# A change to a kernel

A Trainium2 kernel in raw Bass. Each change is traced through the code before it is run; then its result is given, and at the end why.

## The inputs

From the reference program:

~~~python
D_MODEL = 1024
BATCH = 1
SEQ = 512
DEPTH = 2
HEAD_DIM = 64
D_CONV = 512
D_LRU = 512
N_CONV_GROUPS = D_CONV // HEAD_DIM
N_LRU_HEADS = D_LRU // HEAD_DIM
D_MIX = D_CONV + D_LRU
D_IN = 3 * D_CONV + 2 * D_LRU
CONV_A_WIDTH = 3
CONV_B_WIDTH = 4
LRU_C = 8.0
D_FF = 3072
N_EXPERTS = 8
TOP_K = 2
D_FF_EXPERT = 3584
MOE_BLOCK = 128
N_DENSE = (DEPTH + 1) // 2
N_MOE = DEPTH // 2
EPS = 1e-6
kernel_name = "hymba_conv_rglru_moe_trunk"
_drawn_inputs = setup_inputs
def setup_inputs(seed: int = 0) -> dict:
    key = jax.random.key(seed)
    ks = jax.random.split(key, 24)
    f32 = jnp.float32
    def nrm(k, shape, fan_in):
        return jax.random.normal(k, shape, f32) * (fan_in ** -0.5)
    def gain(k, shape):
        return 1.0 + 0.05 * jax.random.normal(k, shape, f32)
    def small(k, shape):
        return 0.02 * jax.random.normal(k, shape, f32)
    u = jax.random.uniform(ks[10], (DEPTH, D_LRU), f32, 0.9, 0.999)
    s_root = u ** (1.0 / LRU_C)
    lam = jnp.log(s_root) - jnp.log1p(-s_root)
    return {
        "x": jax.random.normal(ks[0], (BATCH, SEQ, D_MODEL), f32),
        "norm_mix_g": gain(ks[1], (DEPTH, D_MODEL)),
        "w_in": nrm(ks[2], (DEPTH, D_MODEL, D_IN), D_MODEL),
        "conv_a_w": nrm(ks[3], (DEPTH, CONV_A_WIDTH, D_CONV), CONV_A_WIDTH),
        "conv_a_b": small(ks[4], (DEPTH, D_CONV)),
        "conv_b_w": nrm(ks[5], (DEPTH, CONV_B_WIDTH, D_LRU), CONV_B_WIDTH),
        "conv_b_b": small(ks[6], (DEPTH, D_LRU)),
        "lru_w_r": nrm(ks[7], (DEPTH, N_LRU_HEADS, HEAD_DIM, HEAD_DIM), HEAD_DIM),
        "lru_b_r": small(ks[8], (DEPTH, D_LRU)),
        "lru_w_i": nrm(ks[9], (DEPTH, N_LRU_HEADS, HEAD_DIM, HEAD_DIM), HEAD_DIM),
        "lru_b_i": small(ks[11], (DEPTH, D_LRU)),
        "lru_lambda": lam,
        "mix_out_g": gain(ks[12], (DEPTH, D_MIX)),
        "w_out": nrm(ks[13], (DEPTH, D_MIX, D_MODEL), D_MIX),
        "norm_ffn_g": gain(ks[14], (DEPTH, D_MODEL)),
        "ffn_w1": nrm(ks[15], (N_DENSE, D_MODEL, D_FF), D_MODEL),
        "ffn_w3": nrm(ks[16], (N_DENSE, D_MODEL, D_FF), D_MODEL),
        "ffn_w2": nrm(ks[17], (N_DENSE, D_FF, D_MODEL), D_FF),
        "router_w": nrm(ks[18], (N_MOE, D_MODEL, N_EXPERTS), D_MODEL),
        "expert_w1": nrm(ks[19], (N_MOE, N_EXPERTS, D_MODEL, D_FF_EXPERT), D_MODEL),
        "expert_w3": nrm(ks[20], (N_MOE, N_EXPERTS, D_MODEL, D_FF_EXPERT), D_MODEL),
        "expert_w2": nrm(ks[21], (N_MOE, N_EXPERTS, D_FF_EXPERT, D_MODEL), D_FF_EXPERT),
        "final_g": gain(ks[22], (D_MODEL,)),
    }
def setup_inputs(seed=0):
    import zlib
    import numpy as np
    out = dict(_drawn_inputs(seed))
    spreads = {}
    factors = {'lru_b_r': 4.31, 'lru_b_i': 5.647}
    for name, (base, spread) in spreads.items():
        noise = np.random.default_rng([zlib.crc32(name.encode()), seed]).standard_normal(out[name].shape)
        drawn = base * np.exp(spread * noise) if base else spread * noise
        out[name] = __import__('jax').numpy.asarray(drawn.astype(out[name].dtype))
    for name, factor in factors.items():
        out[name] = (out[name] * factor).astype(out[name].dtype)
    return out
~~~

## The kernel

This version passes the check below. Parts that the changes do not touch are left out, as marked.

~~~python
from contextlib import ExitStack
import concourse.bass as bass
from concourse import mybir
P = 128
F32 = mybir.dt.float32
F32R = mybir.dt.float32r
U32 = mybir.dt.uint32
I32 = mybir.dt.int32
ALU = mybir.AluOpType
ACT = mybir.ActivationFunctionType
AX = mybir.AxisListType.X
D = 1024
T = 512
KD = D // P
TB = T // P
# ... lines 16 to 18 left out
E = 8
EPS = 1e-6
RAW, CONV = 3, 6
UNIT = 2048
MIX_UNITS = 14
# ... lines 24 to 27 left out
WIN = 176
EXT = WIN - P
MID = 152
WIDE = "wide"
GROUP = 512
GROUPS = 3584 // GROUP
UNITS = 6 * GROUPS
LEAD = 5
MORE = (2 * T - 1) // WIN
DEEP = (T - 1) // WIN
VIS = E + MORE + 1
F0 = 2
FFN_BASE = MIX_UNITS
MIX1_BASE = FFN_BASE + 2 * 3 * FFN_G
MOE_BASE = MIX1_BASE + MIX_UNITS
MOE_F = F0 + 2 * 2 * FFN_G
# ... lines 44 to 48 left out
def build_program(nc, x, norm_mix_g, w_in, conv_a_w, conv_a_b, conv_b_w, conv_b_b, lru_w_r, lru_b_r,
                  lru_w_i, lru_b_i, lru_lambda, mix_out_g, w_out, norm_ffn_g, ffn_w1, ffn_w3, ffn_w2,
                  router_w, expert_w1, expert_w3, expert_w2, final_g, out):
    with ExitStack() as ctx:
        def sb(name, shape, dt):
            return ctx.enter_context(nc.sbuf_tensor(name, shape, dt))
        def sem(name):
            return ctx.enter_context(nc.semaphore(name))
        raw = sb("raw", [P, RAW, UNIT], F32)
# ... lines 58 to 60 left out
        RES = sb("RES", [P, TB, D], F32)
        OV = sb("OV", [P, 8192], F32)
# ... lines 63 to 72 left out
        gates = sb("gates", [P, 2, TB], F32)
        addr = sb("addr", [P, 2, TB], U32)
        tok = sb("tok", [P, TB], U32)
        lists = sb("lists", [P, 2, VIS], U32)
# ... lines 77 to 82 stand in the diff
        xc = OV[:, 4096:5120].rearrange("p (c n) -> p c n", c=2)
        sq = OV[:, 5632:6656].rearrange("p (c n) -> p c n", c=2)
        tT, tq, tS, tu = (OV[:, 5120 + 512 * i:5632 + 512 * i] for i in range(4))
        BD = OV[:, 7168:8192].rearrange("p (g j n) -> p g j n", g=2, j=JT)
        xt = OV[:, 0:2048].rearrange("p (b n) -> p b n", b=2)
        x4 = OV[:, 0:4096].rearrange("p (b n) -> p b n", b=TB)
        xa = OV[:, 5120:7168].rearrange("p (b n) -> p b n", b=2)
        junk = OV[:, 2048:4096].rearrange("p (b n) -> p b n", b=2)
        gB = OV[:, 4096:5120]
# ... lines 92 to 97 stand in the diff
        gath = OV[:, 2560:4608].rearrange("p (b n) -> p b n", b=2)
        yt = OV[:, 4608:6656].rearrange("p (b n) -> p b n", b=2)
        c1c = OV[:, 0:2048].rearrange("p (b n) -> p b n", b=2)
# ... lines 101 to 106 stand in the diff
        eio = r3[15]
        vec = rt[14]
        m1, i1, m2, i2, gd, zero8 = (vec[:, a:b] for a, b in ((0, 4), (4, 8), (8, 12), (12, 16), (16, 20), (24, 32)))
        extra, cum, cumx, cbase = (rt[12][:, 8 * i:8 * i + 8] for i in range(4))
# ... lines 111 to 119 left out
        y_rows = nc.dram_tensor("y_rows", [VIS * WIN, D], F32)
        l_rows = nc.dram_tensor("l_rows", [WIN * VIS, 1], U32)
        names = """near_sel near_pos last_wout last_add last_ss last_xt last_T last_hi last_lo small_ok x0 x1 x2 x3 raw00 raw01 raw10 raw11 raw20 raw21 prm_in bd_in gB0_in gB_in gF_in rw_in
          const_ok bd_zero step prm_T prm_ok lam_exp sp_ok rw_hi rw_ok warm_up
          ss_done mean_done rs_done xt_done xT_done xhi_done xlo_done x_stored
          hi_done lo_done z_done xc_ready gr_used gc_used xa_used gate_done tr_done ti_done T_done S_done
          yout_done sq_done stat_done rt_done yn_done yhi_done ylo_done wout_done res_done
          w1_done w3_done w2_done c1_done s1_done sl_done c3_done s3_done hm_done hh_done hl_done
# ... lines 128 to 134 stand in the diff
        win_v = [lanes(w_in[l]) for l in range(LAYERS)]
        wout_v = [lanes(w_out[l]) for l in range(LAYERS)]
# ... lines 137 to 166 left out
        def mix_gate(eng, l, i):
            if i >= CONV:
                eng.wait_ge(s["z_done"], 10 * l + i - CONV + 1)
            elif l > 0:
                for n in ("w1_done", "w3_done", "w2_done"):
                    eng.wait_ge(s[n], MOE_F)
        def group_gate(eng, part, f, df):
            eng.wait_ge(s[("w1_done", "w3_done", "w2_done")[part]], df + (f - 2))
        def unit_free(eng, du, n):
# ... lines 176 to 182 stand in the diff
                with eng.Else():
                    visit(v, None)
        def further_windows(eng, visit, *args):
            eng.wait_ge(s["table_ok"], 1)
# ... lines 187 to 195 stand in the diff
            def load(u0, du, src, parts):
                for h in range(2):
                    if not (isinstance(du, int) and u0 + du < RAW):
                        sp.wait_ge(s["lo_done"], du * 2 + (2 * (u0 - RAW) + h + 1))
                    sp.dma_start(raw[:, u0 % RAW, half(h)].rearrange("p (a b) -> p a b", a=parts // 2),
                                 src[:, h * parts // 2:(h + 1) * parts // 2, :]).then_inc(s[f"raw{u0 % RAW}{h}"], 16)
            for b in range(TB):
                sp.dma_start(RES[:, b, :], x[0, b * P:(b + 1) * P, :]).then_inc(s[f"x{b}"], 16)
                if b == 1:
                    sp.dma_start(gB, norm_mix_g[0].partition_broadcast(P)).then_inc(s["gB0_in"], 16)
# ... lines 206 to 219 left out
            def expert(i, e):
                def up_units(v, n0, g, du):
                    for q in range(2):
                        load(MOE_BASE + n0 + q, du,
                             v[:, bass.ds(e, 1), 4 * q:4 * q + 4, bass.ds(g * GROUP, GROUP)]
                             .rearrange("p e k n -> p (e k) n"), 4)
                def down_units(n0, g, du):
                    for q in range(2):
                        load(MOE_BASE + n0 + q, du,
                             e2_v[:, bass.ds(e, 1), bass.ds(g * 4 + 2 * q, 2), :]
                             .rearrange("p e k n -> p (e k) n"), 2)
                up_units(e1_v, 0, 0, i * UNITS)
                up_units(e3_v, 2, 0, i * UNITS)
                with sp.Fori(1, GROUPS) as g:
                    up_units(e1_v, -2, g, i * UNITS + g * 6)
                    up_units(e3_v, 0, g, i * UNITS + g * 6)
                    down_units(2, g - 1, i * UNITS + g * 6)
                down_units(UNITS - 2, GROUPS - 1, i * UNITS)
            mixer_units(0)
            with sp.Fori(0, 2) as h:
                with sp.Fori(0, FFN_G) as g:
# ... lines 241 to 260 stand in the diff
            sp.wait_ge(s["out_done"], 16 * TB)
        @block.scalar
        def _(act):
            act.wait_ge(s["small_ok"], 3)
            act.activation(warm, mhalf, ACT.Square).then_inc(s["warm_up"], 1)
            for n in ("c1_done", "sl_done", "c3_done", "hh_done"):
                act.sem_inc(s[n], F0)
            act.sem_inc(s["a_free"], 1)
            def split(u0, du, q, halves=(0, 1)):
                r = u0 % RAW
                for h in halves:
                    act.wait_ge(s[f"raw{r}{h}"], q * 16 + 16 * (u0 // RAW + 1))
                    act.activation(whi[:, u0 % CONV, half(h)], raw[:, r, half(h)],
                                   ACT.Copy).then_inc(s["hi_done"], 1)
# ... lines 275 to 277 left out
            def squares(n, scratch):
                if n >= 2:
                    act.wait_ge(s["ss_done"], n - 1)
                act.activation(scratch, RES[:, n % TB, :], ACT.Square,
                               accum_out=SM[:, n:n + 1]).then_inc(s["ss_done"], 1)
# ... lines 283 to 431 left out
            def m_split(i, g, *ns, halves=(0, 1)):
                du = i * UNITS + g * 6
                for n in ns:
                    unit_free(act, du, n)
                    split(MOE_BASE + n, du, i * (UNITS // RAW) + g * 2, halves)
# ... lines 437 to 443 left out
            def low_columns(i, g, u, part, pairs=(0, 1)):
                for p in pairs:
                    if p == 0:
                        act.wait_ge(s["up_half"], i * (2 * GROUPS) + g * 2 + (part + 1))
                    else:
                        act.wait_ge(s["unit_used"], i * UNITS + g * 6 + (CONV + u))
                    act.activation(low[:, pair(p), :], PS[:, pair(p), WIN:2 * WIN],
                                   ACT.Copy).then_inc(s[("w1_low", "w3_low")[part]], 1)
# ... lines 452 to 455 left out
            def heavy_hi(i, g, used=0):
                act.wait_ge(s["h_done"], i * GROUPS + g + (used + 1))
# ... lines 458 to 464 stand in the diff
                with act.Fori(1, GROUPS - 1) as g:
                    silu(i, g, 0)
                    m_split(i, g, 3, 4, 5, 6)
                    hidden_hi(i, g, 2)
# ... lines 469 to 479 stand in the diff
                low_columns(i, g, 0, 0, (0,))
                m_split(i, g, 4, halves=(1,))
# ... lines 482 to 490 stand in the diff
                m_split(i, 0, 6, 7)
                low_columns(i, 0, 4, 1)
                m_split(i, 0, 8)
# ... lines 494 to 500 stand in the diff
                ext = c is not None
                if ext:
                    heavy(i)
                else:
                    light(i)
                x_split(i + 1)
                x_split_ext(i + 1)
                m_split(i, GROUPS - 1, 7, 8, 9, 10)
                act.wait_ge(s["unit_used"], i * UNITS + (CONV + UNITS))
                act.wait_ge(s["y_stored"], i * 32 + 16)
                if ext:
                    act.activation(yt[0:EXT, 1, :].rearrange("p (a n) -> p a n", a=2), PS[64:64 + EXT, 6:8, :],
                                   ACT.Copy).then_inc(s["y_part"], 1)
                else:
# ... lines 515 to 520 stand in the diff
                else:
# ... lines 522 to 528 left out
                if l == 0:
                    act.wait_ge(s["rw_in"], 16)
                    act.activation(RW[:, :, 0:E], praw, ACT.Copy).then_inc(s["rw_hi"], 1)
# ... lines 532 to 555 left out
            act.activation(gates[:, 1, :], gd, ACT.Exp).then_inc(s["gate_exp"], 1)
# ... lines 557 to 560 left out
            for t in range(4):
# ... lines 562 to 571 stand in the diff
                dve.sem_inc(s[n], F0)
            for n in ("h_done", "hid_ok"):
                dve.sem_inc(s[n], 1)
            steps = [0]
            def step(ins):
                steps[0] += 1
                ins.then_inc(s["step"], 1)
                dve.wait_ge(s["step"], steps[0])
            def split(u0, du, halves=(0, 1)):
                w = u0 % CONV
                for h in halves:
                    dve.wait_ge(s["hi_done"], du * 2 + (2 * u0 + h + 1))
                    dve.tensor_tensor(wlo[:, w, half(h)], raw[:, u0 % RAW, half(h)], whi[:, w, half(h)].bitcast(F32),
                                      ALU.subtract).then_inc(s["lo_done"], 1)
# ... lines 586 to 592 left out
            def x_lo(n):
# ... lines 594 to 607 left out
                cols = slice(b * P, (b + 1) * P)
# ... lines 609 to 809 left out
            def m_split(i, g, *ns, halves=(0, 1)):
                du = i * UNITS + g * 6
                for n in ns:
                    unit_free(dve, du, n)
                    split(MOE_BASE + n, du, halves)
            def gated(i, g, n):
                t = i * GROUPS + g
                dve.wait_ge(s["unit_used"], i * UNITS + g * 6 + (CONV + n))
                dve.wait_ge(s["a_free"], t + 2)
                dve.tensor_tensor(hM, PS[:, 2, :], sA, ALU.mult).then_inc(s["h_done"], 1)
            def hidden_lo(i, g, bk):
                dve.wait_ge(s["hid_hi"], i * GROUPS + g + 1)
                dve.tensor_tensor(hidL, PS[:, bk, :], hidH.bitcast(F32), ALU.subtract).then_inc(s["hid_ok"], 1)
            def heavy_sum(i, g, part, pairs=(0, 1)):
                for p in pairs:
                    dve.wait_ge(s[("w1_low", "w3_low")[part]], i * (2 * GROUPS) + g * 2 + (p + 1))
                    dve.tensor_tensor((up1, hv)[part][:, pair(p), :], PS[:, pair(p), 0:WIN], low[:, pair(p), :],
                                      ALU.add).then_inc(s[("w1_sum", "w3_sum")[part]], 1)
                if part:
                    dve.wait_ge(s["w3_sum"], i * (2 * GROUPS) + g * 2 + 2)
                    dve.wait_ge(s["w1_silu"], i * (2 * GROUPS) + g * 2 + 2)
                    dve.tensor_tensor(hv, hv, up1, ALU.mult).then_inc(s["h_done"], 1)
            def heavy_lo(i, g, used=0):
                dve.wait_ge(s["hid_hi"], i * GROUPS + g + used)
# ... lines 834 to 858 stand in the diff
                heavy_sum(i, g, 0, (0,))
# ... lines 860 to 878 stand in the diff
                if ext:
                    heavy(i)
                else:
                    light(i)
                x_split(i + 1)
                x_split_ext(i + 1)
                m_split(i, GROUPS - 1, 7, 8, 9, 10)
                dve.wait_ge(s["y_part"], i + 1)
                if ext:
                    dve.tensor_tensor(yt[0:EXT, 1, :].rearrange("p (a n) -> p a n", a=2), PS[0:EXT, 6:8, :],
                                      yt[0:EXT, 1, :].rearrange("p (a n) -> p a n", a=2),
# ... lines 890 to 895 stand in the diff
                dve.wait_ge(s["lam_exp"], 1)
# ... lines 897 to 946 left out
            def every(v):
                return v.unsqueeze(1).broadcast_to([P, TB, E])
            L = PS[:, 2, 0:TB * E].rearrange("p (b e) -> p b e", b=TB)
# ... lines 950 to 955 stand in the diff
                    dve.tensor_tensor(gd, m2, m1, ALU.subtract).then_inc(s["gd_ok"], 1)
                step(dve.tensor_tensor(eq, v, each(m), ALU.is_equal))
                step(dve.scalar_tensor_tensor(eq, eio, -float(E), eq, ALU.add, ALU.mult))
# ... lines 959 to 963 left out
            dve.tensor_scalar(near, above, 2.0, None, ALU.is_lt).then_inc(s["near_sel"], 1)
# ... lines 965 to 973 left out
            dve.tensor_copy(idx[0:WIN - P, 1:2], PS[0:WIN - P, 3, 1:2]).then_inc(s["idx_ok"], 1)
# ... lines 975 to 996 left out
            count = pos[:, 32:40]
# ... lines 998 to 1011 left out
            step(dve.tensor_copy(ev[:, 7:8], cum[:, E - 1:E]))
            if MORE + 1 < 7:
                step(dve.memset(ev[:, MORE + 1:7], 0.0))
# ... lines 1015 to 1023 stand in the diff
            for d in range(2, DEEP + 1):
                step(dve.scalar_tensor_tensor(wn, rank, float(WIN * d), wn, ALU.is_ge, ALU.add))
            step(dve.tensor_tensor(ad, wn, every(cbase), ALU.add))
# ... lines 1027 to 1030 left out
            for n, k in enumerate((k1, k2)):
                step(dve.tensor_tensor(eq, ad, k, ALU.mult))
                step(dve.tensor_reduce((i1, i2)[n], eq, AX, ALU.add))
                ins = dve.tensor_copy(addr[:, n, :], (i1, i2)[n])
# ... lines 1035 to 1060 stand in the diff
            mean(4 * TB + 3)
            finish(2)
            finish(3)
        @block.gpsimd
        def _(pool):
            def rsqrt(n):
                pool.wait_ge(s["mean_done"], n + 1)
                pool.tensor_tensor(SM[:, 40 + n:41 + n], SM[:, 20 + n:21 + n], mhalf, ALU.pow).then_inc(s["rs_done"], 1)
# ... lines 1069 to 1090 left out
            made(pool.affine_select(out=ident[:, :], in_=ident[:, :], compare_op=ALU.not_equal, fill=1.0, base=0,
                                    pattern=[[-1, P]], channel_multiplier=1))
            made(pool.affine_select(out=tri[:, :], in_=tri[:, :], compare_op=ALU.is_gt, fill=0.0, base=0,
                                    pattern=[[1, P]], channel_multiplier=-1))
            pool.wait_ge(s["bd_zero"], k[0])
            made(pool.memset(groups[0:64, 0:64], 1.0 / 64))
            pool.wait_ge(s["bd_zero"], k[0])
# ... lines 1098 to 1103 stand in the diff
            gate_weights(0)
            pool.wait_ge(s["yout_done"], 6)
# ... lines 1106 to 1109 left out
            pool.memset(gath[:, 0, :], 0.0).then_inc(s["list_zero"], 1)
            pool.wait_ge(s["list_zero"], 1)
            y_v = y_rows[:, :].rearrange("(s v) n -> s v n", v=VIS)
            l_v = l_rows[:, :].rearrange("(s v) one -> s (v one)", v=VIS)
            blocks = ((0, P), (P, WIN))
            zeros = gath[:, 0:1, :]
# ... lines 1116 to 1123 stand in the diff
            gain(2, norm_mix_g[1])
            pool.wait_ge(s["gate_done"], 4)
            gate_weights(1)
            pool.wait_ge(s["y_stored"], 16)
            pool.wait_ge(s["list_out"], n_zero)
            pool.sem_inc(s["zero_out"], 1)
# ... lines 1130 to 1136 left out
            pool.iota(eio, pattern=[[0, TB], [1, E]], base=0, channel_multiplier=0,
                      allow_small_or_imprecise_dtypes=True).then_inc(s["const_ok"], 1)
            pool.iota(slots, pattern=[[1, WIN]], base=0, channel_multiplier=0,
                      allow_small_or_imprecise_dtypes=True).then_inc(s["const_ok"], 1)
            pool.iota(tokf, pattern=[[P, TB]], base=0, channel_multiplier=1,
                      allow_small_or_imprecise_dtypes=True).then_inc(s["const_ok"], 1)
# ... lines 1143 to 1150 left out
            def held(semaphore, value):
                pool.wait_ge(semaphore, value)
                pool.sem_inc(s["turns"], 1)
# ... lines 1154 to 1163 left out
            def visit(i):
                gather(i + 1)
                held(s["y_evac"], i * 2 + 6)
                for n, (a, b) in enumerate(blocks):
                    pool.dma_start(y_v[a:b, bass.ds(i, 1), :].rearrange("s v n -> s (v n)"),
                                   yt[0:b - a, n, :]).then_inc(s["y_stored"], 16)
                held(s["y_stored"], i * 32 + 48)
                held(s["gath_in"], i * 32 + 64)
# ... lines 1172 to 1174 left out
            for n in range(2):
                for b in range(TB):
                    pool.indirect_dma_start(l_rows[:, :], bass.IndirectOffsetOnAxis(addr[:, n, b:b + 1], 0),
                                            tok[:, b:b + 1], None).then_inc(s["list_out"], 16)
# ... lines 1179 to 1196 stand in the diff
                rsqrt(n)
        @block.tensor
        def _(pe):
            for n in ("w1_done", "w3_done", "w2_done"):
                pe.sem_inc(s[n], F0)
            pe.sem_inc(s["unit_used"], CONV)
            def mm(out_, lhsT, rhs, start, stop):
                return pe.matmul(out_, lhsT, rhs, start=start, stop=stop, skip_group_check=True)
# ... lines 1205 to 1270 left out
            def router(b):
                if b < TB - 1:
                    pe.wait_ge(s["xlo_done"], 3 * TB + b + 1)
                cols = slice(b * P, b * P + P)
# ... lines 1275 to 1283 left out
            def mixer(l):
# ... lines 1285 to 1325 left out
                for b, places in ((0, range(4)), (1, range(4)), (0, (4, 5)), (1, (4, 5)), (0, (6, 7)), (1, (6, 7)),
# ... lines 1327 to 1334 left out
                    cols = slice(b * P, b * P + P)
# ... lines 1336 to 1421 left out
            def gT(i):
                pe.wait_ge(s["gath_in"], i * 32 + 32)
                for k in range(KD):
                    ins = pe.transpose(PS[:, k // 4, (k % 4) * P:(k % 4 + 1) * P],
                                       gath[:, 0, k * P:(k + 1) * P], ident[:, :])
                ins.then_inc(s["gT_done"], 1)
            def gT_ext():
                for k in range(KD):
                    ins = pe.transpose(PS[:, 2 + k // 4, (k % 4) * P:(k % 4 + 1) * P],
                                       gath[:, 1, k * P:(k + 1) * P], ident[:, :])
                ins.then_inc(s["gT_done"], 1)
# ... lines 1433 to 1462 left out
            def m_down(i, g, n0, first, last, ext, quarters=(0, 1, 2, 3)):
                for q in range(2):
                    u = MOE_BASE + n0 + q
                    w = u % CONV
                    for j in range(2):
# ... lines 1468 to 1483 left out
                        if j:
                            ins.then_inc(s["unit_used"], 1)
# ... lines 1486 to 1492 left out
            def m_T(i, g, bk):
                pe.wait_ge(s["h_done"], i * GROUPS + g + 2)
# ... lines 1495 to 1501 stand in the diff
                m_up(i, 0, 2, 1)
                with pe.Fori(1, GROUPS) as g:
                    pe.wait_ge(s["a_free"], i * GROUPS + g + 1)
                    m_up(i, g, -2, 0)
                    with pe.If(g < 2):
                        m_T(i, 0, 1)
                    with pe.Else():
                        pe.wait_ge(s["hid_ok"], i * GROUPS + g + 1)
                    m_up(i, g, 0, 1)
# ... lines 1511 to 1520 stand in the diff
                def both(width):
                    heavy_up(i, g, n0, 0, free, width)
                    heavy_up(i, g, n0 + 2, 1, True, width)
                if c is WIDE:
                    both(WIN)
                else:
                    with pe.If(c < 2):
# ... lines 1528 to 1543 stand in the diff
            def visit(i, c):
                if c is None:
# ... lines 1546 to 1551 stand in the diff
            def last_turns():
                x_T(2, 0)
                x_T(2, 1)
            for h in range(2):
                channel_mixer(FFN_BASE + h * 3 * FFN_G, 0, F0 + h * 2 * FFN_G, 0, 2 * FFN_G, HALF, h * HALF,
                              2 * h if h else None, early=None if h else lambda: x_T(1, TB - 1),
                              between=last_turns if h else None)
# ... lines 1559 to 1581 left out
            mm(PS[:, 5, 0:32], ones[:, :], pre[:, 0:32], False, True)
            mm(PS[:, 5, 32:40], ones[:, :], pre[:, 32:40], True, True).then_inc(s["pos_done"], 1)
            keep_busy(2, 4)
# ... lines 1585 to 1591 stand in the diff
def kernel(**inputs):
# ... lines 1593 to 1596 left out
    arrays, args = {}, []
    for name in _INS:
        a = np.ascontiguousarray(inputs[name])
        arrays[f"in_{name}"] = a
        args.append(nc.dram_tensor(f"in_{name}", a.shape, mybir.dt.from_np(a.dtype), kind="ExternalInput").ap())
    args.append(nc.dram_tensor("out_0", (1, T, D), F32, kind="ExternalOutput").ap())
# ... lines 1603 to 1605 left out
~~~

## The check

Each version is built for the chip and then run in the instruction-level simulator with its race detector on. The run must end, and the outputs must be finite and agree with the reference within bounds. A version can fail by a data race, a semaphore race, a deadlock, NaN or inf, wrong values, a read of memory that it has not written, or a refusal by the build. The simulator fills memory that was never written with NaN and refuses most reads of bytes that still belong to an earlier tile.

## Change 1, to the kernel above

~~~diff
--- before.py
+++ after.py
@@ -77,6 +77,7 @@
         idx = sb("idx", [P, 2], U32)
         sizes = sb("sizes", [1, E], I32)
         table = sb("table", [1, 8], I32)
+        fin = sb("fin", [P, 16], F32)
         PS = ctx.enter_context(nc.psum_tensor("PS", [P, 8, 512], F32))
         mhalf, eps1, tiny, warm = (small[:, i:i + 1] for i in range(4))
         Y = OV[:, 0:4096].rearrange("p (t n) -> p t n", t=KD)
@@ -92,6 +93,10 @@
         prow = OV[:, 5120:5248]
         XF = XN.rearrange("p a k n -> p (a k n)")
         XX = XF[:, 0:2 * KD * WIN].rearrange("p (a k n) -> p a k n", a=2, k=KD)
+        yTop, yExt = (XF[:, 2 * D * i:2 * D * i + D].rearrange("p (a n) -> p a n", a=2) for i in range(2))
+        yTopLo = XF[:, D:2 * D].rearrange("p (a n) -> p a n", a=2)
+        yExtLo = XF[:, 5 * D + 512:6 * D + 512].rearrange("p (a n) -> p a n", a=2)
+        maps = XF[:, 4 * D + 512:5 * D + 512].rearrange("p (a n) -> p a n", a=2)
         hidH, hidL, hidE = (XF[:, 3 * D + GROUP * i:3 * D + GROUP * i + GROUP] for i in range(3))
         hidH3, hidL3, hidE3 = (v.rearrange("p (t n) -> p t n", n=P) for v in (hidH, hidL, hidE))
         c1, s1, sl, c3, hm = (OV[:, 512 * i:512 * i + 512].rearrange("p (b n) -> p b n", b=2) for i in range(5))
@@ -101,6 +106,10 @@
         sA, hM = (OV[:, GROUP * i:GROUP * i + GROUP] for i in range(2))
         low, up1, hv = (OV[:, 4 * WIN * i:4 * WIN * (i + 1)].rearrange("p (t n) -> p t n", n=WIN) for i in range(3))
         gF = OV[:, 7168:8192]
+        toks = OV[:, 6656:7168]
+        pcol, pext, from7, val7, listf, c7, gate7 = (fin[:, a:b] for a, b in
+                                                     ((0, 1), (1, 2), (2, 3), (3, 4), (4, 6), (6, 7), (8, 12)))
+        fetched = (gath[:, 0, :], gath[:, 1, :], yt[:, 0, :], yt[:, 1, :])
         rt = [OV[:, 6656 + 32 * i:6688 + 32 * i] for i in range(16)]
         above, near, near_at = (rt[1][:, 8 * i:8 * i + TB] for i in range(3))
         r3 = [v.rearrange("p (b e) -> p b e", b=TB) for v in rt]
@@ -128,7 +137,7 @@
           hid_zero unit_used up_half a_free h_done T_ready hid_hi hid_ok w1_low w1_sum w1_silu w3_low w3_sum
           y_part y_evac gath_in gT_done ghi_done glo_done y_stored
           log_done log_sb log_T first_sel first_list gd_ok gate_exp sel_ok pos_done addr_ok list_zero zero_out list_out lists_in idx_ok turns sizes_ok table_ok
-          fin0 fin1 fin2 fin3 fin_acc fin_ready out_done""".split()
+          fin0 fin1 fin2 fin3 fin_acc fin_ready out_done map_ok ty_hi ty_lo t_done last_acc const_col add_half map_part iota_ok gate7_ok""".split()
         s = {n: sem(n) for n in names}
         def lanes(v):
             return v.rearrange("(k p) n -> p k n", p=P)
@@ -176,7 +185,7 @@
             eng.wait_ge(s["unit_used"], du + (n + 1))
         def first_windows(eng, visit):
             eng.wait_ge(s["sizes_ok"], 1)
-            with eng.Fori(0, E) as v:
+            with eng.Fori(0, E - 1) as v:
                 c = eng.value_load(sizes[0:1, bass.ds(v, 1)], min_val=0, max_val=2)
                 with eng.If(c > 0):
                     visit(v, c)
@@ -187,9 +196,16 @@
             n_more = eng.value_load(table[0:1, 7:8], min_val=0, max_val=MORE)
             with eng.Fori(0, MORE) as j:
                 with eng.If(j < n_more):
-                    visit(j + E, *args)
+                    visit(j + (E - 1), *args)
                 with eng.Else():
                     eng.nop()
+            return n_more
+        def last_window(eng, visit, n_more):
+            c = eng.value_load(sizes[0:1, E - 1:E], min_val=0, max_val=2)
+            with eng.If(c > 0):
+                visit(n_more + (E - 1), c)
+            with eng.Else():
+                visit(n_more + (E - 1), None)
         block = ctx.enter_context(nc.Block())
         @block.sync
         def _(sp):
@@ -241,20 +257,16 @@
                     group(FFN_BASE, h * (3 * FFN_G) + g * 3, g, lambda c: w1_v[:, :, c], lambda c: w3_v[:, :, c],
                           lambda k: w2_v[:, k, :])
             mixer_units(1)
-            with sp.Fori(0, E) as v:
+            with sp.Fori(0, E - 1) as v:
                 expert(v, v)
             sp.wait_ge(s["table_ok"], 1)
             n_more = sp.value_load(table[0:1, 7:8], min_val=0, max_val=MORE)
             with sp.Fori(0, MORE) as j:
                 with sp.If(j < n_more):
-                    expert(j + E, sp.value_load(table[0:1, bass.ds(j, 1)], min_val=0, max_val=E - 1))
+                    expert(j + (E - 1), sp.value_load(table[0:1, bass.ds(j, 1)], min_val=0, max_val=E - 1))
                 with sp.Else():
                     sp.nop()
-            for n in range(LEAD):
-                u = MOE_BASE + E * UNITS + n
-                for h in range(2):
-                    sp.wait_ge(s["lo_done"], n_more * (2 * UNITS) + (2 * (u - RAW) + h + 1))
-                    sp.sem_inc(s[f"raw{u % RAW}{h}"], 16)
+            expert(n_more + (E - 1), E - 1)
             for b in range(TB):
                 sp.wait_ge(s["fin_ready"], b + 1)
                 sp.dma_start(out[0, b * P:(b + 1) * P, :], RES[:, b, :]).then_inc(s["out_done"], 16)
@@ -458,7 +470,7 @@
                 act.wait_ge(s["unit_used"], i * UNITS + g * 6 + (CONV * used + 4))
                 act.activation(hidH3, hv[:, :, 0:P], ACT.Copy)
                 act.activation(hidE3[:, :, 0:EXT], hv[:, :, P:WIN], ACT.Copy).then_inc(s["hid_hi"], 1)
-            def light(i):
+            def light(i, ends=(3, 4, 5, 6)):
                 silu(i, 0, 2)
                 m_split(i, 0, 5, 6, 7, 8)
                 hidden_hi(i, 0, 1)
@@ -469,11 +481,11 @@
                     m_split(i, g, 7, 8)
                 g = GROUPS - 1
                 silu(i, g, 0)
-                m_split(i, g, 3, 4, 5, 6)
+                m_split(i, g, *ends)
                 hidden_hi(i, g, 2)
                 for n in ("w1_low", "w1_silu", "w3_low"):
                     act.sem_inc(s[n], 2 * GROUPS)
-            def heavy_group(i, g):
+            def heavy_group(i, g, ends=(5, 6)):
                 act.wait_ge(s["w3_sum"], i * (2 * GROUPS) + g * 2)
                 m_split(i, g, 3)
                 m_split(i, g, 4, halves=(0,))
@@ -482,9 +494,9 @@
                 low_columns(i, g, 0, 0, (1,))
                 heavy_silu(i, g)
                 heavy_hi(i, g)
-                m_split(i, g, 5, 6)
+                m_split(i, g, *ends)
                 low_columns(i, g, 2, 1)
-            def heavy(i):
+            def heavy(i, ends=(5, 6)):
                 m_split(i, 0, 5)
                 low_columns(i, 0, 2, 0)
                 heavy_silu(i, 0)
@@ -494,7 +506,7 @@
                 with act.Fori(1, GROUPS - 1) as g:
                     heavy_group(i, g)
                     m_split(i, g, 7, 8)
-                heavy_group(i, GROUPS - 1)
+                heavy_group(i, GROUPS - 1, ends)
                 heavy_hi(i, GROUPS - 1, 1)
                 act.sem_inc(s["a_free"], GROUPS)
             def visit(i, c):
@@ -515,6 +527,15 @@
                     act.sem_inc(s["y_part"], 1)
                 act.activation(yt[:, 0, :].rearrange("p (a n) -> p a n", a=2), PS[:, 4:6, :],
                                ACT.Copy).then_inc(s["y_evac"], 1)
+            def last_visit(i, c):
+                if c is not None:
+                    heavy(i, (5,))
+                else:
+                    light(i, (3, 4, 5))
+                act.wait_ge(s["unit_used"], i * UNITS + (CONV + UNITS))
+                for part, first in ((yTop, 4), (yExt, 6)):
+                    for h in range(2):
+                        act.activation(part[:, h, :], PS[:, first + h, :], ACT.Copy).then_inc(s["ty_hi"], 1)
             for l in range(LAYERS):
                 if l == 0:
                     start_norm()
@@ -562,10 +583,10 @@
                 act.activation(hidE3[:, t, :], ident[:, :], ACT.Copy).then_inc(s["hid_zero"], 1)
             act.wait_ge(s["hid_zero"], 4)
             first_windows(act, visit)
-            further_windows(act, visit, WIDE)
+            last_window(act, last_visit, further_windows(act, visit, WIDE))
             for b in range(TB):
-                act.wait_ge(s["fin_acc"], b + 1)
-                squares(4 * TB + b, PS[:, 2 * (b % 2):2 * (b % 2) + 2, :].rearrange("p a n -> p (a n)"))
+                act.wait_ge(s["last_acc"], b + 1)
+                squares(4 * TB + b, OV[:, D * (b % 2):D * (b % 2) + D])
         @block.vector
         def _(dve):
             for n in ("s1_done", "s3_done", "hm_done", "hl_done"):
@@ -834,25 +855,31 @@
                 dve.tensor_tensor(hidL3, hv[:, :, 0:P], hidH3.bitcast(F32), ALU.subtract)
                 dve.tensor_tensor(hidE3[:, :, 64:64 + EXT], hv[:, :, P:WIN], hidE3[:, :, 0:EXT].bitcast(F32),
                                   ALU.subtract).then_inc(s["hid_ok"], 1)
-            def light(i):
+            def light_group(i, g):
+                m_split(i, g, 3, 4)
+                gated(i, g, 2)
+                m_split(i, g, 5, 6)
+                hidden_lo(i, g, 2)
+                m_split(i, g, 7, 8)
+            def light(i, ends=(5, 6), between=None):
                 m_split(i, 0, 5, 6)
                 gated(i, 0, 4)
                 m_split(i, 0, 7, 8)
                 hidden_lo(i, 0, 1)
-                with dve.Fori(1, GROUPS - 1) as g:
-                    m_split(i, g, 3, 4)
-                    gated(i, g, 2)
-                    m_split(i, g, 5, 6)
-                    hidden_lo(i, g, 2)
-                    m_split(i, g, 7, 8)
+                with dve.Fori(1, GROUPS - 2 if between else GROUPS - 1) as g:
+                    light_group(i, g)
+                if between:
+                    between(0)
+                    light_group(i, GROUPS - 2)
+                    between(1)
                 g = GROUPS - 1
                 m_split(i, g, 3, 4)
                 gated(i, g, 2)
-                m_split(i, g, 5, 6)
+                m_split(i, g, *ends)
                 hidden_lo(i, g, 2)
                 for n in ("w1_sum", "w3_sum"):
                     dve.sem_inc(s[n], 2 * GROUPS)
-            def heavy_group(i, g):
+            def heavy_group(i, g, ends=(5, 6)):
                 m_split(i, g, 3)
                 m_split(i, g, 4, halves=(0,))
                 dve.wait_ge(s["h_done"], i * GROUPS + g + 1)
@@ -860,19 +887,24 @@
                 m_split(i, g, 4, halves=(1,))
                 heavy_sum(i, g, 0, (1,))
                 heavy_lo(i, g)
-                m_split(i, g, 5, 6)
+                m_split(i, g, *ends)
                 dve.wait_ge(s["hid_ok"], i * GROUPS + g + 1)
                 heavy_sum(i, g, 1)
-            def heavy(i):
+            def heavy(i, ends=(5, 6), between=None):
                 m_split(i, 0, 5)
                 heavy_sum(i, 0, 0)
                 m_split(i, 0, 6, 7)
                 heavy_sum(i, 0, 1)
                 m_split(i, 0, 8)
-                with dve.Fori(1, GROUPS - 1) as g:
+                with dve.Fori(1, GROUPS - 2 if between else GROUPS - 1) as g:
                     heavy_group(i, g)
                     m_split(i, g, 7, 8)
-                heavy_group(i, GROUPS - 1)
+                if between:
+                    between(0)
+                    heavy_group(i, GROUPS - 2)
+                    m_split(i, GROUPS - 2, 7, 8)
+                    between(1)
+                heavy_group(i, GROUPS - 1, ends)
                 heavy_lo(i, GROUPS - 1, 1)
             def visit(i, c):
                 ext = c is not None
@@ -890,6 +922,40 @@
                                       ALU.add).then_inc(s["y_evac"], 1)
                 else:
                     dve.sem_inc(s["y_evac"], 1)
+            def add_experts(b):
+                dve.wait_ge(s[f"fin{b}"], 32)
+                for n in range(2):
+                    ins = dve.scalar_tensor_tensor(RES[:, b, :], fetched[2 * (b % 2) + n], gates[:, n, b:b + 1],
+                                                   RES[:, b, :], ALU.mult, ALU.add)
+                    if n == 0:
+                        step_add(ins, b)
+                ins.then_inc(s["fin_acc"], 1)
+            def step_add(ins, b):
+                ins.then_inc(s["add_half"], 1)
+                dve.wait_ge(s["add_half"], b + 1)
+            def token_maps():
+                for n in range(2):
+                    dve.tensor_copy(listf[:, n:n + 1], idx[:, n:n + 1]).then_inc(s["map_part"], 1)
+                dve.wait_ge(s["map_part"], 2)
+                dve.wait_ge(s["iota_ok"], 1)
+                for n, v in enumerate((from7, val7)):
+                    dve.tensor_scalar(maps[:, n, :], toks, listf[:, n:n + 1], v, ALU.is_equal,
+                                      ALU.mult).then_inc(s["map_ok"], 1)
+            def last_visit(i, c):
+                dve.wait_ge(s["idx_ok"], i + 1)
+                token_maps()
+                if c is not None:
+                    heavy(i, (5,), add_experts)
+                else:
+                    light(i, (5,), add_experts)
+                add_experts(2)
+                add_experts(3)
+            def last_lo():
+                for n, (part, low_part, first) in enumerate(((yTop, yTopLo, 4), (yExt, yExtLo, 6))):
+                    for h in range(2):
+                        dve.wait_ge(s["ty_hi"], 2 * n + h + 1)
+                        dve.tensor_tensor(low_part[:, h, :], PS[:, first + h, :], part[:, h, :].bitcast(F32),
+                                          ALU.subtract).then_inc(s["ty_lo"], 1)
             def constants():
                 step(dve.tensor_scalar(prm2[:, 0:16], prm[:, C_BR:C_BR + 16], 0.5, None, ALU.mult))
                 step(dve.tensor_scalar(lamw[:, 16:24], lam, -2.0, 0.0, ALU.mult, ALU.max))
@@ -950,6 +1016,7 @@
             eq, k1, L2, k2 = r3[2], r3[3], r3[4], r3[5]
             dve.wait_ge(s["log_T"], 1)
             dve.wait_ge(s["const_ok"], 4)
+            dve.wait_ge(s["const_col"], 3)
             def pick(v, m, i, mask):
                 step(dve.tensor_reduce(m, v, AX, ALU.max))
                 if m is m2:
@@ -1015,9 +1082,11 @@
             dve.tensor_copy(table[:, :], ev[0:1, 0:8]).then_inc(s["table_ok"], 1)
             x_split(0)
             x_split_ext(0)
+            step(dve.tensor_scalar(r3[7], eio, float(E - 1), cum[:, E - 1:E], ALU.is_equal, ALU.mult))
+            step(dve.tensor_tensor(eio, eio, r3[7], ALU.add))
             step(dve.tensor_tensor(cumx, cum, extra, ALU.subtract))
-            step(dve.tensor_scalar(cumx, cumx, float(E - 1), None, ALU.add))
-            step(dve.tensor_tensor(cbase, cumx, r3[15][:, 0, :], ALU.subtract))
+            step(dve.tensor_scalar(cumx, cumx, float(E - 2), None, ALU.add))
+            step(dve.tensor_tensor(cbase, cumx, eio[:, 0, :], ALU.subtract))
             w1m = eq
             step(dve.tensor_scalar(w1m, rank, float(WIN), None, ALU.is_ge))
             step(dve.tensor_copy(wn, w1m))
@@ -1035,26 +1104,34 @@
                 if n == 0:
                     step(ins)
             ins.then_inc(s["addr_ok"], 1)
+            from_7 = OV[:, 6688:6696].rearrange("p (n b) -> p n b", n=2)
+            step(dve.tensor_tensor(from_7[:, 0, :], gates[:, 0, :], k1[:, :, E - 1], ALU.mult))
+            step(dve.tensor_tensor(from_7[:, 1, :], gates[:, 1, :], k2[:, :, E - 1], ALU.mult))
+            step(dve.tensor_tensor(gate7, from_7[:, 0, :], from_7[:, 1, :], ALU.add))
+            step(dve.tensor_scalar(c7, count[:, E - 1:E], float(WIN), None, ALU.min))
+            step(dve.tensor_tensor(from7, pcol, c7, ALU.is_lt))
+            step(dve.tensor_scalar(c7, c7, -float(P), None, ALU.add))
+            dve.tensor_tensor(val7, pext, c7, ALU.is_lt).then_inc(s["gate7_ok"], 1)
             for i in range(3, LEAD):
                 split(MOE_BASE + i, 0)
             step(dve.memset(yt[0:WIN - P, 1, :], 0.0))
             first_windows(dve, visit)
-            further_windows(dve, visit, WIDE)
+            last_window(dve, last_visit, further_windows(dve, visit, WIDE))
+            last_lo()
             dve.wait_ge(s["gF_in"], 16)
-            def add_experts(b):
-                g1, g2 = (OV[:, D * (j % 7):D * (j % 7) + D] for j in (2 * b, 2 * b + 1))
-                dve.wait_ge(s[f"fin{b}"], 32)
-                step(dve.scalar_tensor_tensor(RES[:, b, :], g1, gates[:, 0, b:b + 1], RES[:, b, :], ALU.mult, ALU.add))
-                dve.scalar_tensor_tensor(RES[:, b, :], g2, gates[:, 1, b:b + 1], RES[:, b, :], ALU.mult,
-                                         ALU.add).then_inc(s["fin_acc"], 1)
+            def add_last(b):
+                dve.wait_ge(s["t_done"], b + 1)
+                r = RES[:, b, :].rearrange("p (a n) -> p a n", a=2)
+                dve.scalar_tensor_tensor(r, PS[:, 2 * b:2 * b + 2, :], gate7[:, b:b + 1], r, ALU.mult,
+                                         ALU.add).then_inc(s["last_acc"], 1)
             def finish(b):
                 n = 4 * TB + b
                 dve.wait_ge(s["rs_done"], n + 1)
                 dve.scalar_tensor_tensor(RES[:, b, :], RES[:, b, :], SM[:, 40 + n:41 + n], gF, ALU.mult,
                                          ALU.mult).then_inc(s["fin_ready"], 1)
-            add_experts(0)
+            add_last(0)
             for b in range(1, TB):
-                add_experts(b)
+                add_last(b)
                 mean(4 * TB + b - 1)
                 if b > 1:
                     finish(b - 2)
@@ -1098,6 +1175,14 @@
             made(pool.memset(groups[64:P, 64:P], 1.0 / 64))
             pool.wait_ge(s["bd_zero"], k[0])
             pool.sem_inc(s["const_ok"], 1)
+            pool.iota(pcol, pattern=[[0, 1]], base=0, channel_multiplier=1,
+                      allow_small_or_imprecise_dtypes=True).then_inc(s["const_col"], 1)
+            pool.wait_ge(s["const_col"], 1)
+            pool.iota(pext[0:64], pattern=[[0, 1]], base=0, channel_multiplier=1,
+                      allow_small_or_imprecise_dtypes=True).then_inc(s["const_col"], 1)
+            pool.wait_ge(s["const_col"], 2)
+            pool.iota(pext[64:P], pattern=[[0, 1]], base=0, channel_multiplier=1,
+                      allow_small_or_imprecise_dtypes=True).then_inc(s["const_col"], 1)
             pool.wait_ge(s["small_ok"], 3)
             for n in range(TB):
                 rsqrt(n)
@@ -1116,8 +1201,8 @@
             n_zero = 16 * (2 * (VIS - E) + 1)
             for j in range(VIS - E):
                 pool.wait_ge(s["w1_done"], F0 + 4 * (j + 1))
-                pool.dma_start(y_v[0:P, E + j:E + j + 1, :], zeros).then_inc(s["list_out" if j else "y_stored"], 16)
-                pool.dma_start(y_v[P:WIN, E + j:E + j + 1, :], zeros[0:WIN - P]).then_inc(s["list_out"], 16)
+                pool.dma_start(y_v[0:P, E - 1 + j:E + j, :], zeros).then_inc(s["list_out" if j else "y_stored"], 16)
+                pool.dma_start(y_v[P:WIN, E - 1 + j:E + j, :], zeros[0:WIN - P]).then_inc(s["list_out"], 16)
             for a, b in blocks:
                 pool.dma_start(l_v[a:b, :], gath[0:b - a, 0, 0:VIS].bitcast(U32)).then_inc(s["list_out"], 16)
             pool.wait_ge(s["xt_done"], 8)
@@ -1179,18 +1264,20 @@
             pool.wait_ge(s["list_out"], n_zero + 16 * 2 * TB)
             for n, (a, b) in enumerate(blocks):
                 pool.dma_start(lists[0:b - a, n, :], l_v[a:b, :]).then_inc(s["lists_in"], 16)
-            pool.wait_ge(s["lists_in"], 32)
-            with pool.Fori(0, E) as v:
+            pool.dma_start(lists[64:64 + WIN - P, 1, :], l_v[P:WIN, :]).then_inc(s["lists_in"], 16)
+            pool.wait_ge(s["lists_in"], 48)
+            pool.wait_ge(s["gate7_ok"], 1)
+            pool.iota(toks, pattern=[[1, T]], base=0, channel_multiplier=0,
+                      allow_small_or_imprecise_dtypes=True).then_inc(s["iota_ok"], 1)
+            with pool.Fori(0, E - 1) as v:
                 visit(v)
-            further_windows(pool, visit)
-            n_more = pool.value_load(table[0:1, 7:8], min_val=0, max_val=MORE)
-            held(s["gT_done"], n_more * 2 + (2 * E + 2))
+            n_more = further_windows(pool, visit)
+            held(s["gT_done"], n_more * 2 + 2 * E)
             for b in range(TB):
+                if b >= 2:
+                    pool.wait_ge(s["fin_acc"], b - 1)
                 for n in range(2):
-                    j = 2 * b + n
-                    if j == 7:
-                        pool.wait_ge(s["fin_acc"], 1)
-                    pool.indirect_dma_start(OV[:, D * (j % 7):D * (j % 7) + D], None, y_rows[:, :],
+                    pool.indirect_dma_start(fetched[2 * (b % 2) + n], None, y_rows[:, :],
                                             bass.IndirectOffsetOnAxis(addr[:, n, b:b + 1], 0)
                                             ).then_inc(s[f"fin{b}"], 16)
             for n in range(4 * TB, 5 * TB):
@@ -1495,7 +1582,7 @@
                 for t in range(4):
                     ins = pe.transpose(PS[:, bk, t * P:(t + 1) * P], hM[:, t * P:(t + 1) * P], ident[:, :])
                 ins.then_inc(s["T_ready"], 1)
-            def light(i):
+            def light(i, last=False):
                 pe.wait_ge(s["glo_done"], i * 3 + 2)
                 m_up(i, 0, 0, 0)
                 pe.wait_ge(s["glo_done"], i * 3 + 3)
@@ -1511,10 +1598,12 @@
                     pe.wait_ge(s["hid_ok"], i * GROUPS + g + 1)
                     group_down(i, g, False)
                     m_T(i, g, 2)
-                pe.wait_ge(s["a_free"], i * GROUPS + (GROUPS + 1))
-                gT(i + 1)
+                if not last:
+                    pe.wait_ge(s["a_free"], i * GROUPS + (GROUPS + 1))
+                    gT(i + 1)
                 pe.wait_ge(s["hid_ok"], i * GROUPS + (GROUPS + 1))
-                gT_ext()
+                if not last:
+                    gT_ext()
                 m_down(i, 0, UNITS - 2, False, True, False)
                 pe.sem_inc(s["up_half"], 2 * GROUPS)
             def heavy_ups(i, g, n0, free, c):
@@ -1528,16 +1617,17 @@
                         both(MID)
                     with pe.Else():
                         both(WIN)
-            def heavy(i, c):
+            def heavy(i, c, last=False):
                 pe.wait_ge(s["glo_done"], i * 3 + 3)
                 heavy_ups(i, 0, 0, False, WIDE)
                 with pe.Fori(1, GROUPS) as g:
                     heavy_ups(i, g, -2, True, c)
                     pe.wait_ge(s["hid_ok"], i * GROUPS + g + 1)
                     group_down(i, g, True)
-                pe.wait_ge(s["w3_sum"], i * (2 * GROUPS) + 2 * GROUPS)
-                gT(i + 1)
-                gT_ext()
+                if not last:
+                    pe.wait_ge(s["w3_sum"], i * (2 * GROUPS) + 2 * GROUPS)
+                    gT(i + 1)
+                    gT_ext()
                 pe.wait_ge(s["hid_ok"], i * GROUPS + (GROUPS + 1))
                 m_down(i, 0, UNITS - 2, False, True, True)
                 pe.sem_inc(s["T_ready"], GROUPS)
@@ -1546,6 +1636,21 @@
                     light(i)
                 else:
                     heavy(i, c)
+            def last_visit(i, c):
+                if c is None:
+                    light(i, True)
+                else:
+                    heavy(i, c, True)
+            def to_tokens(b, n):
+                cols = slice(b * P, b * P + P)
+                for h in range(2):
+                    for part, first in (((yTop, yTopLo), (yExt, yExtLo))[n][0], True), (((yTop, yTopLo), (yExt, yExtLo))[n][1], False):
+                        if b == 0:
+                            pe.wait_ge(s["ty_hi" if first else "ty_lo"], 2 * n + h + 1)
+                        ins = mm(PS[:, 2 * b + h, :], maps[:, n, cols], part[:, h, :], n == 0 and first,
+                                 n == 1 and not first)
+                if n:
+                    ins.then_inc(s["t_done"], 1)
             mixer(0)
             pe.wait_ge(s["xlo_done"], 6)
             pe.wait_ge(s["res_done"], 4)
@@ -1585,7 +1690,15 @@
             gT(0)
             gT_ext()
             first_windows(pe, visit)
-            further_windows(pe, visit, WIDE)
+            last_window(pe, last_visit, further_windows(pe, visit, WIDE))
+            pe.wait_ge(s["map_ok"], 2)
+            to_tokens(0, 0)
+            to_tokens(1, 0)
+            to_tokens(0, 1)
+            to_tokens(1, 1)
+            for b in (2, 3):
+                to_tokens(b, 0)
+                to_tokens(b, 1)
 _INS = ["x", "norm_mix_g", "w_in", "conv_a_w", "conv_a_b", "conv_b_w", "conv_b_b", "lru_w_r", "lru_b_r",
         "lru_w_i", "lru_b_i", "lru_lambda", "mix_out_g", "w_out", "norm_ffn_g", "ffn_w1", "ffn_w3", "ffn_w2",
         "router_w", "expert_w1", "expert_w3", "expert_w2", "final_g"]
~~~

### Trace

1. The hunks in order.
- New SBUF tensor `fin` [128,16], cut into `pcol`, `pext`, `from7`, `val7`, `listf`, `c7`, `gate7`.
- Views of `XF`: `yTop` 0:1024, `yTopLo` 1024:2048, `yExt` 2048:3072, `maps` 4608:5632, `yExtLo` 5632:6656.
- `toks` = OV 6656:7168; `fetched` = two `gath` and two `yt` blocks.
- Ten new semaphores.
- `first_windows` runs 7 visits; further visits are numbered from 7; `last_window` is visit `n_more + 7`.
- SP: expert 7 loads last; the `LEAD` padding increments go.
- ACT: `ends` shortens the last group; `last_visit` copies banks 4..7; `squares` waits on `last_acc`, scratch in OV 0:2048.
- DVE: `between` hooks, `add_experts`, `token_maps`, `last_lo`, shifted `eio`/`cbase`, `gate7`, `from7`, `val7`, `add_last`.
- Pool: three column iotas, zero rows shifted to index 7, third `lists` load, `toks` iota, final gathers into `fetched`.
- PE: `last` drops `gT`/`gT_ext`; `to_tokens` accumulates into banks 0..7.

2. Constants. MORE = 1023 // 176 = 5, VIS = 14, UNITS = 42, EXT = 48. `hidH`, `hidL`, `hidE` occupy XF 3072:4608, so `maps` overlaps none of them, nor `XX` (0:2816). The shape and dtype of `XN` are left out.

3. Does the unit count still close? The last group has g = 6, du = 42i + 36. Split n is unit 42i + 36 + n, so n = 5 is unit 41 of the visit, the last one SP loads. `ends=(3,4,5)` and `(5,)` stop there. The removed padding fed splits 6..10 of the final visit's last group, which are no longer made. The removed SP waits were on `lo_done` only, and the output DMAs still wait on `fin_ready`.

4. Pool's `held(s["gT_done"], n_more * 2 + 2 * E)`. PE increments twice before the loop and twice in each of 7 + n_more ordinary visits: 16 + 2·n_more. The wait matches, so `gath` is free. Pool's own `held(s["y_stored"], i * 32 + 48)` has freed `yt` from the store. DVE's last `yt` write came before `y_evac`. The gathers into `fetched` for b = 2, 3 wait on `fin_acc` 1 and 2, which follow both reads of those blocks.

5. Addresses. `eio[7]` becomes 7 + cum7. For a token in expert 7's first window the visit index is 7 + cum7 = 7 + n_more. Further windows give eio + 1 + cbase = cumx + 7, the new numbering. The zero DMAs cover indices 7..12, and n_more ≤ 5 keeps 7 + n_more ≤ 12, so the gathered rows for expert 7's first window are zeros. Indices 0..6 are stored by visits. No unwritten `y_rows` row is fetched.

6. `toks` overwrites `rt`. Pool waits on `gate7_ok`, raised by the last routing instruction, which comes after every earlier DVE reader. PE's reads of routing data precede `pos_done`. `from_7` sits in rt[1], dead after `near` and `below` are used. `token_maps` waits on `iota_ok`. `idx_ok ≥ i + 1` depends on `gather`, whose lines are left out.

7. `pext[64:P]` by iota with base 0 holds 0..63 again if the channel counts from the slice start; the Trainium skill does not say. This affects values only when count7 > 128.

8. Is `yExt` written in PSUM before ACT copies it? `last_visit` copies banks 6 and 7 on all 128 partitions, also on the light path, where `m_down(..., False)` has ext false. Banks 6:8 then hold older data, multiplied by `val7` = 0 in `maps`. This is harmless if finite. With 512 tokens, two picks each and eight experts, the mean count is 128, so some earlier visit was likely heavy and wrote them. `hidE3` spans 128 columns seeded from `ident`, so those writes plausibly cover every partition; the matmul lines are left out.

9. Do ACT and DVE collide on banks 4..7? ACT copies bank 4, 5, 6, 7, each raising `ty_hi`. DVE reads bank 4 + k only after `ty_hi ≥ k + 1`, when ACT has finished that bank and never returns. They stay in different banks. ACT's write of `yTop` over `XX` follows `unit_used ≥ 42i + 48`, after every PE read of `XX`.

10. PE writes in `to_tokens`. Order: (0,0), (1,0), (0,1), (1,1), then b = 2, 3. Banks 0..3 are written first. Their last readers in the visit are `silu`, `gated`, `hidden_hi`, `hidden_lo`, `low_columns`, `heavy_sum`. PE waited on `hid_ok ≥ 7i + 8` before the final `m_down`, which follows the last of these through `hid_hi` and `h_done`. On light, `hidden_lo` reads bank 2 and itself raises `hid_ok`. Banks 4..7 are written for b = 2, 3 after the waits in (0,0) and (0,1) reach `ty_lo ≥ 4`, so DVE's reads are complete.

11. Accumulation flags. For bank 2b + h: start on (n=0, hi), none on (0, lo) and (1, hi), stop on (1, lo). Each bank has one open group, all 128 partitions and 512 columns. The Trainium skill's page "PSUM — Partial Sum Buffer" states that a start clears only the bank that holds the output, so interleaving b = 0 and b = 1 does no harm. For b = 1 no waits occur, but (0,0) and (0,1) have already waited on PE's sequencer. `t_done` reaches 1 at (0,1), attached to the last matmul, and matmuls complete in order.

12. `add_last(0)` reads banks 0:2 after `t_done ≥ 1` while PE writes banks 2:4; disjoint. Does it race `add_experts` on `RES[:, b]`? For b = 3, `add_experts(3)` ends with `fin_acc` and DVE never waits on it directly. Between them lie `last_lo` waits on `ty_hi`, which ACT raises without depending on `fin_acc`. But `last_lo` instructions follow on DVE and raise `ty_lo`; PE waits on these, then raises `t_done`, which DVE waits on. DVE's queue is strict FIFO, so that chain passes through instructions issued after `add_experts(3)`. Whether the detector counts a later completion as covering an earlier one is not printed; this is the thinnest order.

13. `squares` scratch in OV 0:2048 overlays `low`, `up1`, `hv`, `sA`, `hM`. It runs after `last_acc`, downstream of the whole last visit. The `ss_done ≥ n - 1` wait separates reuse of a scratch half.

14. Operand legality. `is_equal` with two fp32 pointers `listf`, `from7` shares one dtype. `add_last` has one PSUM tensor input. `maps`, `yTop` share `XF`'s dtype. `tensor_copy(listf, idx)` reads all 128 partitions of `idx[:, 1]`; the third `lists` load fills 64:112, and partitions 48:64 and 112:128 depend on the left-out `gather`, while line 974 writes only 0:48. If nothing writes them, the read is of unwritten bytes.

15. Weighing. No printed line forces a fault on every schedule. Possible ones, by order met: the full-height `idx[:, 1]` read, then banks 6:8 on a light last visit, then the `RES` order of step 12. The counts of steps 3 to 5 close exactly. The riskiest new access is `add_last` on `RES`, closed by `dve.wait_ge(s["t_done"], b + 1)` through `ty_lo`. The forecast is a pass, with moderate confidence.

Verdict before the run: it passes the check (chance of passing: 57 in 100).

### Result

The version failed with a data race.

~~~text
RaceCondition: Serialization hazard (Pool instruction with Q7 core 0 writing SBUF partitions 64-79 then Pool instruction with Q7 core 4 writing SBUF partitions 64-79): the earlier instruction is Pool instruction #22 and engine Pool is only synchronized with Pool instructions through #21 when the current instruction issues; two Q7 cores both reading, or both writing, the same 16 SBUF partitions at the same time can corrupt data and hang the Pool engine (seen on trn2 hardware). Make the Pool engine wait for the earlier instruction's completion before it issues the current one.
Earlier instruction:
I-5604 :  PL Iota wait:S[const_col]>=2 out=[dt.float32@fin_set+1025:[[16, 64], [1, 1]]] pattern=[[0, 1]] base=0 channel_multiplier=1  update:S[const_col]++1
Current instruction:
I-5607 :  PL TensorTensor wait:S[mean_done]>=1 out=[dt.float32@SM_set+40:[[64, 128], [1, 1]]] in=[dt.float32@SM_set+20:[[64, 128], [1, 1]], dt.float32@small_set:[[8, 128], [1, 1]]] op=AluOpType.pow  update:S[rs_done]++1
~~~

## Trying a fix

The message pairs Pool instruction #22, the third new column iota, with the first `rsqrt`. Offset 1025 in `fin` is 64 rows of 16 plus column 1, so the output is `pext[64:P]`. Its Q7 cores are counted from partition 64, so core 0 writes partitions 64-79. The `pow` writes a column of `SM` from partition 0, where core 4 owns 64-79. Between them Pool waits only for `small_ok` and `mean_done`; its last `const_col` wait, at 2, covers #21. The change added this iota with no wait behind it. Pool must wait for the third `const_col` increment before any later Pool compute instruction. Directly behind the iota covers all of them. The other printed half-height Pool write, `groups[64:P, 64:P]`, already has its `bd_zero` wait.

~~~diff
--- before.py
+++ after.py
@@ -1184,4 +1184,5 @@
             pool.iota(pext[64:P], pattern=[[0, 1]], base=0, channel_multiplier=1,
                       allow_small_or_imprecise_dtypes=True).then_inc(s["const_col"], 1)
+            pool.wait_ge(s["const_col"], 3)
             pool.wait_ge(s["small_ok"], 3)
             for n in range(TB):
~~~

With three iotas each adding one, `const_col` reaches 3 only when the last has completed, so the first `rsqrt` issues after it. The wait needs nothing from another engine and cannot deadlock, and no other count changes. The remaining risk is a fault that this early stop hid: the full-height read of `idx[:, 1]`, stale banks 6 and 7 on a light last visit, or an order around the final gathers. Those rest partly on left-out lines, so a pass is likely but not certain. Chance of passing: 77 in 100.

The patched version passed the check.

The pass confirms that the missing Pool order was the fault; the patched version was not run on a chip. The added wait cures it, giving up only overlap of the third iota with later Pool work. "The other printed half-height Pool write" is inexact: `groups[0:64, 0:64]` and `pext[0:64]` are half-height too, but start at partition 0, and each has a wait behind it. No printed place needs the same mend.

## Why change 1 failed

The two tensors share no bytes. The deciding rule comes from the message: two cores that both write the same 16 partitions must be ordered. The Trainium skill's "GPSIMD Engine Reference" agrees that consecutive Pool instructions are no barrier between cores. Before the change, the `bd_zero` wait after the last `groups` write gave that order. The message reports corruption and hangs on trn2.

The trace in hindsight. Step 7 stood on the faulty line and asked only about values: "`pext[64:P]` by iota with base 0 holds 0..63 again". No step looked at the Pool instruction after it or counted waits on `const_col`.

The printed code showed the gap. The first two iotas are each followed by `pool.wait_ge(s["const_col"], ...)` with 1 and 2, the third by none. Step 15's "No printed line forces a fault on every schedule" is therefore false: the missing order is static. Its list of possible faults omits this one, and its claim that `add_last` on `RES` is the riskiest new access and its forecast of a pass fall with it.

The counts in steps 2 to 5 hold on recount. The three suspicions in step 15 (`idx[:, 1]`, banks 6:8, `RES`) concern lines that the patched version keeps unchanged. They raised nothing in the simulator, which settles nothing about the chip.

To carry over. When two Pool compute instructions start at different partitions, different Q7 cores can serve the same 16 partitions. If both read or both write those partitions, even in different tensors, check that Pool is ordered after the first one's completion before it issues the second. A wait by another engine on that semaphore does not alone give that order: Pool itself needs a wait, on the instruction's semaphore or on something that follows its completion, or an explicit drain.
